# A change to a kernel

A Trainium2 kernel in raw Bass. Each change is traced through the code before it is run; then its result is given, and at the end why.

## The inputs

From the reference program:

~~~python
D_MODEL = 2048
BATCH = 1
SEQ = 256
DEPTH = 1
DEC_BATCH = 1
DEC_SEQ = 64
PAST_LEN = 256
CHUNK = 64
M_HEADS = 8
M_DK = 128
M_DV = 128
F_BIAS = 3.0
A_HEADS = 8
A_KV = 2
A_DH = 128
I_HEADS = 8
I_DH = 64
TOPK_MAX = 256
Q_BLOCK = 128
N_MEM = 256
C_HEADS = 4
C_DH = 256
N_BRANCH = 3
BRANCH_W = 1024
D_FF = 5632
CONV_W = 3
ROPE_THETA = 500000.0
ROPE_FRAC = 4
EPS = 1e-6
NEG = -1e30
IN_SPLITS = (M_HEADS * M_DK, M_HEADS * M_DK, M_HEADS * M_DV, M_HEADS * M_DV, M_HEADS, M_HEADS,
             A_HEADS * A_DH, A_KV * A_DH, A_KV * A_DH, I_HEADS * I_DH, I_DH, I_HEADS,
             C_HEADS * C_DH, N_BRANCH * D_MODEL)
IN_WIDTH = sum(IN_SPLITS)
kernel_name = "hybrid_mlstm_dsa_memxattn_convffn_step"
_drawn_inputs = setup_inputs
def setup_inputs(seed: int = 0) -> dict:
    key = jax.random.key(seed)
    ks = jax.random.split(key, 28)
    f32 = jnp.float32
    def nrm(k, shape, scale=1.0):
        return jax.random.normal(k, shape, f32) * scale
    F2 = 2 * D_FF
    return {
        "x_prompt": nrm(ks[0], (BATCH, SEQ, D_MODEL)),
        "x_sample": nrm(ks[1], (DEC_BATCH, DEC_SEQ, D_MODEL)),
        "mem_prompt": nrm(ks[2], (BATCH, N_MEM, D_MODEL)),
        "cache_dsa_k": nrm(ks[3], (DEPTH, DEC_BATCH, PAST_LEN, A_KV, A_DH)),
        "cache_dsa_v": nrm(ks[4], (DEPTH, DEC_BATCH, PAST_LEN, A_KV, A_DH)),
        "cache_dsa_kidx": nrm(ks[5], (DEPTH, DEC_BATCH, PAST_LEN, I_DH)),
        "state_mlstm_C": nrm(ks[6], (DEPTH, DEC_BATCH, M_HEADS, M_DV, M_DK), M_DK ** -0.5),
        "state_mlstm_n": nrm(ks[7], (DEPTH, DEC_BATCH, M_HEADS, M_DK), M_DK ** -0.5),
        "state_mlstm_m": nrm(ks[8], (DEPTH, DEC_BATCH, M_HEADS)),
        "state_ffn_conv": nrm(ks[9], (DEPTH, DEC_BATCH, CONV_W - 1, F2)),
        "cache_mem_k": nrm(ks[10], (DEPTH, DEC_BATCH, N_MEM, C_HEADS, C_DH)),
        "cache_mem_v": nrm(ks[11], (DEPTH, DEC_BATCH, N_MEM, C_HEADS, C_DH)),
        "g_mix": 1.0 + nrm(ks[12], (DEPTH, D_MODEL), 0.05),
        "w_in": nrm(ks[13], (DEPTH, D_MODEL, IN_WIDTH), D_MODEL ** -0.5),
        "b_igate": nrm(ks[14], (DEPTH, M_HEADS), 0.1),
        "b_fgate": F_BIAS + nrm(ks[15], (DEPTH, M_HEADS), 0.5),
        "w_branch": nrm(ks[16], (DEPTH, N_BRANCH, BRANCH_W, D_MODEL), BRANCH_W ** -0.5),
        "w_out": nrm(ks[17], (DEPTH, D_MODEL, D_MODEL), D_MODEL ** -0.5),
        "g_mem": 1.0 + nrm(ks[18], (DEPTH, D_MODEL), 0.05),
        "w_mem_kv": nrm(ks[19], (DEPTH, D_MODEL, 2 * C_HEADS * C_DH), D_MODEL ** -0.5),
        "g_ffn": 1.0 + nrm(ks[20], (DEPTH, D_MODEL), 0.05),
        "w_up": nrm(ks[21], (DEPTH, D_MODEL, F2), D_MODEL ** -0.5),
        "conv_w": nrm(ks[22], (DEPTH, CONV_W, F2), CONV_W ** -0.5),
        "conv_b": nrm(ks[23], (DEPTH, F2), 0.02),
        "w_down": nrm(ks[24], (DEPTH, D_FF, D_MODEL), D_FF ** -0.5),
        "g_final": 1.0 + nrm(ks[25], (D_MODEL,), 0.05),
    }
def setup_inputs(seed=0):
    import zlib
    import numpy as np
    out = dict(_drawn_inputs(seed))
    spreads = {}
    factors = {'conv_b': 4.487}
    for name, (base, spread) in spreads.items():
        noise = np.random.default_rng([zlib.crc32(name.encode()), seed]).standard_normal(out[name].shape)
        drawn = base * np.exp(spread * noise) if base else spread * noise
        out[name] = __import__('jax').numpy.asarray(drawn.astype(out[name].dtype))
    for name, factor in factors.items():
        out[name] = (out[name] * factor).astype(out[name].dtype)
    return out
~~~

## The kernel

This version passes the check below. Parts that the changes do not touch are left out, as marked.

~~~python
from contextlib import ExitStack, contextmanager
import numpy as np
import concourse.bass as bass
from concourse import mybir
F32 = mybir.dt.float32
F32R = mybir.dt.float32r
ACT = mybir.ActivationFunctionType
ALU = mybir.AluOpType
AX = mybir.AxisListType
ds = bass.ds
P = 128
D = 2048
TP, TS = 256, 64
T = TP + TS
PAST = 256
SS = PAST + TS
CH = 64
NCH = T // CH
KT = D // P
MH, AH, IH, CHD = 8, 8, 8, 4
NMEM = 256
# ... lines 22 to 40 left out
UK = 8
LEAD = 2
U_C, T_C = 0, 0
# ... lines 44 to 52 left out
X_ROWS = (P, P, TS)
KEYS = P + TP
Y_BATCHES = ((0, 0), (0, 1), (1, 0), (1, 1), (2, 0), (2, 1), (0, 2), (0, 3), (1, 2), (1, 3))
X_0, X_2, X_4, X_E = 0, TP, KEYS, KEYS + CH
X_I = X_E
XW = X_I + CH
BRANCHES = (0, 2, 1)
KV_UNITS = [u for n in range(4) for u in (("k", 0, n), ("v", 0, 2 * n), ("k", 1, n), ("v", 0, 2 * n + 1))]
KV_UNITS += [("k", 2, n) for n in range(4)] + [("v", 1, n) for n in range(8)] + [("k", 3, n) for n in range(4)]
KV_LAST = {(kind, h): j for j, (kind, h, n) in enumerate(KV_UNITS)}
U_CQ, T_CQ = len(KV_UNITS), CHD
MEM_SUM, MEM_ROW, X_SUM, X_ROW = 12, 14, 19, 21
WARM = 24
# ... lines 66 to 71 stand in the diff
CW = C_ADM + KEYS
C_FIRST = 384
SWAP128 = [(n + 16) % 32 for n in range(32)]
SWAP64 = [(n + 8) % 16 if n < 16 else n for n in range(32)]
# ... lines 76 to 96 left out
class Steps:
    def __init__(self, eng, sem):
        self.eng, self.sem, self.n, self.base = eng, sem, 0, 0
    def did(self, ins):
        ins.then_inc(self.sem, 1)
        self.n += 1
    def settle(self):
        self.eng.wait_ge(self.sem, self.base + self.n)
# ... lines 105 to 112 left out
class Place:
# ... lines 114 to 121 left out
    def through(self, j):
        return self.lap * RING + (self.u + j + 1 + RING)
    def split(self, j):
        return self.lap * RING + (self.u + j + 1)
    def bank(self, t):
        return (self.t + t) % 2
    def bank_free(self, t):
        return self.pair + ((self.t + t) // 2 + 1)
    def bank_read(self, t):
        return self.pair + ((self.t + t) // 2 + 2)
# ... lines 132 to 134 left out
def layer(nc, a, o):
    with ExitStack() as ctx:
        BASE = (nc.sbuf_base + 63) // 64 * 64
        END = nc.sbuf_usable_end - BASE
        R_RING = 0
        R_XN = R_RING + 3 * RING * UK * P * 4
        R_BC = R_XN + 2 * KT * T * 4
        R_BA = R_BC + 2 * 8 * T * 4
        R_BB = R_BA + 2 * 8 * T * 4
        R_K = R_BB + 2 * 8 * T * 4
        R_S = R_K + CW * 4
        R_W = R_S + 4224
        def at(name, off, shape, dt=F32):
            size = int(np.prod(shape)) * 4
            assert off + size <= END, name
            return nc.alloc_sbuf_tensor_at(name, [P] + shape, dt, offset=BASE + off)
        class Region:
            def __init__(self, off, end):
                self.off, self.end = off, end
            def __call__(self, name, shape, dt=F32):
                t = at(name, self.off, shape, dt)
                self.off += (int(np.prod(shape)) * 4 + 31) // 32 * 32
                assert self.off <= self.end, (name, self.off, self.end)
                return t
# ... lines 159 to 174 left out
        WE = END
        wc = Region(R_W, WE)
        kf = wc("mem_k_features", [CHD, 2, NMEM])
        mv = wc("mem_v_tokens", [CHD, 2, 256])
        minv = wc("mem_inverse_rms", [NMEM])
        mnv = wc("mem_inverse_rms_cols", [2])
        warm = wc("sqrt_table", [2])
        pro = Region(wc.off, WE)
# ... lines 183 to 185 left out
        memT = at("memT", R_XN, [KT, NMEM])
        sums_at = Region(R_XN + KT * NMEM * 4, R_BC)
# ... lines 188 to 190 left out
        nvar = sums_at("norm_var", [3, 4])
        diag = sums_at("inverse_diagonal", [T])
        zeros = at("zeros", R_BC, [3, P], F32R)
        mboth = at("mem_hi_lo", R_BA, [2, KT, NMEM], F32R)
# ... lines 195 to 211 stand in the diff
        rb = Region(R_BB, R_K)
        iqT = rb("index_qT", [4, T + CH])
        ki2 = rb("index_kT", [T])
# ... lines 215 to 230 stand in the diff
        DEs = wa("decays_sample", [P])
        DEi = wa("decays_inter", [2, CH])
        kw = wa("k_weighted", [2, P])
        kws = wa("k_weighted_sample", [2, P])
# ... lines 235 to 241 left out
        top8 = wb("top8", [3, 8])
# ... lines 243 to 283 left out
        psum = [ctx.enter_context(nc.psum_tensor(f"bank{n}", [P, 512], F32)) for n in range(8)]
        G, M = psum[0:2], psum[2:8]
        y_banks = M[0:5] + G
        K_BANKS = ((M[4], M[5]), (M[2], M[3]), (M[0],), (M[4], M[5]))
        def sem(name):
            return ctx.enter_context(nc.semaphore(name))
        tables_in, cache_in, gains_in, ident_in, rows_in = (sem(n) for n in ("tables_in", "cache_in", "gains_in", "identity_in",
                                                                             "rows_in"))
        mem_in, x_in = [sem(f"mem_in{n}") for n in range(4)], [sem(f"x_in{n}") for n in range(4)]
        hi_first, lo_first = (sem(n + "_first") for n in ("w_hi", "w_lo"))
        raw_in = [sem(f"raw_in{n}") for n in range(RING)]
        w_hi, w_lo, w_used = sem("w_hi"), sem("w_lo"), sem("w_used")
        bank_read = [sem("bank_read0"), sem("bank_read1")]
        act_own, dve_own = sem("act_own"), sem("dve_own")
        sp_passed, pool_passed, dve_passed = (sem(n) for n in ("sp_passed", "pool_passed", "dve_passed"))
        mm_hi, mm_lo = (sem("mem_" + n) for n in ("hi", "lo"))
        t_ones, t_zero, t_sq, t_red, t_sum, t_tot, t_inv, t_dg, t_row, x_red, x_sum, p_own = (
            sem(n) for n in ("sqrt_ones", "zeros", "squares", "mem_square_parts", "mem_square_sums", "totals", "inverse_rms", "inverse_diagonal", "inverse_rows",
                             "x_square_parts", "x_square_sums", "pool_own"))
        sums, variances, roots = sem("sums"), sem("variances"), sem("roots")
        n_x, n_hi, n_lo = sem("norm_x"), sem("norm_hi"), sem("norm_lo")
        c_pad, a_pad = sem("c_q_padding"), sem("a_padding")
        t_minv = sem("mem_inverse_row_read")
# ... lines 307 to 312 stand in the diff
            sem("b_" + n) for n in ("v_transposed", "gates_transposed", "v_tokens", "if_rows",
                                    "index_w", "swapped", "roped", "k_out", "v_out"))
        i_lg, i_relu, i_acc, i_key = (sem("i_" + n) for n in ("logits", "relu", "score", "sample_keys"))
        g_0, g_f8, g_l, g_a, g_X, g_xo, g_mo = (sem("g_" + n) for n in ("zeros", "f_rows", "ln", "ig_minus_b", "rows",
                                                                         "rows_out", "m_out"))
        a_dm, a_De, a_s0, a_vn, a_sd, a_tok, a_s1, a_dn, a_hn, a_hT, a_co, a_cn, a_ga, a_hi, a_lo, a_out = (
            sem("a_" + n) for n in ("masked", "decays", "scores", "v_tokens", "decayed", "values", "states", "denominators",
                                    "h_tokens", "h_turned", "C_prompt", "C_sample", "gated", "hi", "lo", "C_out"))
        g_e = sem("g_exp_minus_m")
        a_de, a_ds = [sem(f"a_rows_in{e}") for e in range(2)], sem("a_pair_in")
        a_tri = sem("a_pair_mask")
        r_own, q_sw, q_rope, q_sc, q_nm, q_exp, q_pn, q_pt, q_pT, q_pv, q_hi, q_lo = (
            sem("q_" + n) for n in ("rotating", "swapped", "roped", "scores", "negmax", "exp", "probs",
                                    "transposes", "pT", "values", "hi", "lo"))
        m_sum, m_hi, m_lo = (sem("m_" + n) for n in ("sum", "hi", "lo"))
        f_us, f_ext, f_c0, f_conv, f_th, f_y, f_hi, f_lo, f_rms = (
            sem("f_" + n) for n in ("state", "ext", "tap2", "conv", "tanh", "y", "hi", "lo", "rms"))
        h_sq, h_sum, h_hi, h_lo, h_g, h_last = (sem("h_" + n) for n in ("square", "square_sum", "hi", "lo", "scaled", "last_tile"))
        y_T, y_act, y_dve, y_out, u_out = (
            sem(n) for n in ("y_transposed", "y_tokens_act", "y_tokens_dve", "y_out", "u_out"))
# ... lines 333 to 344 left out
        def kv_stored(eng):
            eng.wait_ge(c_ko, 16 * CHD)
            eng.wait_ge(c_vo, 16 * CHD)
        block = ctx.enter_context(nc.Block())
        @block.sync
        def _(sp):
            def mem_chunk(n):
                sp.dma_start(memT[:, 4 * n:4 * n + 4, :].rearrange("p k t -> p (k t)"),
                             a["memT"][:, n * 4 * NMEM:(n + 1) * 4 * NMEM]).then_inc(mem_in[n], 16)
# ... lines 354 to 364 left out
            def load(pl, j, src, n=UK):
                sp.wait_ge(w_lo, pl.free(j))
                sp.sem_inc(sp_passed, 1)
# ... lines 368 to 433 left out
        def _(pe):
            pe.sem_inc(w_used, RING)
            pe.sem_inc(c_pv, 2)
            def multiply(pl, t, units, n, m=P, parts=None, each=None, c0=0, between=None):
                b = pl.bank(t)
                pe.wait_ge(bank_read[b], pl.bank_free(t))
                out = G[b][0:m, c0:n]
                for un, (j, hi, lo, k0, nk) in enumerate(units):
# ... lines 442 to 445 left out
                    pe.wait_ge(w_lo, pl.through(j))
# ... lines 447 to 454 left out
                    last.then_inc(w_used, 1)
            def tile_x(pl, t, j, each=None, c0=0):
                multiply(pl, t, [(j, xhi, xlo, 0, UK), (j + 1, xhi, xlo, UK, UK)], T, each=each, c0=c0)
            def k_unit(pl, head, j, un):
                h, l = v_units(whi, pl.slot(j)), v_units(wlo, pl.slot(j))
                for k in range(4):
                    k_ = 4 * un + k
                    if j == 0 and k == 2:
                        pe.wait_ge(w_lo, pl.through(0))
# ... lines 464 to 477 left out
                last.then_inc(w_used, 1)
            def v_unit(pl, j, un):
                h, l = (w[:, pl.slot(j), :, :].rearrange("p (k four) c -> p k (four c)", four=4) for w in (whi, wlo))
                pe.wait_ge(w_hi, pl.split(j))
                for k in range(2):
                    k_ = 2 * un + k
                    for m in range(2):
                        tok = slice(m * P, m * P + P)
                        pe.matmul(G[m][:, :], mhi[:, k_, tok], h[:, k, :], start=k_ == 0, stop=False)
                        pe.matmul(G[m][:, :], mlo[:, k_, tok], h[:, k, :], start=False, stop=False)
                    if k == 0:
                        pe.wait_ge(w_lo, pl.through(j))
                    for m in range(2):
                        last = pe.matmul(G[m][:, :], mhi[:, k_, m * P:m * P + P], l[:, k, :], start=False, stop=k_ == KT - 1)
                last.then_inc(w_used, 1)
            def turn(out, in_):
                return pe.transpose(out, in_, ident[0:in_.shape[0], 0:in_.shape[0]])
            def mm(out, lhsT, rhs, first=True, last=True):
                return pe.matmul(out, lhsT, rhs, start=first, stop=last)
            def square_sums(n, starts):
                pe.wait_ge(ident_in, 16)
                pe.wait_ge(x_sum if n else t_sum, 1)
                for u, t in enumerate(starts):
                    last = mm(M[n][:, u:u + 1], sq_sum[:, n, t:t + P], K[:, C_ONE:C_ONE + 1])
                last.then_inc(t_tot, 1)
            def inverse_rows(n, width):
# ... lines 504 to 519 stand in the diff
                for m in range(2):
                    b = M[5] if m == 0 else M[0]
                    for t in range(2):
                        turn(b[:, t * P:t * P + P], c_p[:, t, m * P:m * P + P])
# ... lines 524 to 540 stand in the diff
            pe.wait_ge(t_zero, 1)
            for n in range(WARM):
                pe.matmul(M[5][:, 0:NMEM], zeros[:, 0, :], zeros[:, 1:3, :].rearrange("p k c -> p (k c)"), start=True, stop=True)
            for j, (kind, h, un) in enumerate(KV_UNITS):
                if j == MEM_SUM:
                    square_sums(0, (0, P))
                if j == MEM_ROW:
                    inverse_rows(0, NMEM)
# ... lines 549 to 552 left out
                if kind == "v" and un == 0:
                    for m in range(2):
                        pe.wait_ge(bank_read[m], plc.bank_free(2 * h + m))
                if kind == "k" and h == 2 and un == 0:
                    pe.wait_ge(t_minv, 1)
                if kind == "k" and h == 3 and un == 0:
                    pe.wait_ge(c_kf, 1)
                if kind == "k":
                    pe.wait_ge(*((w_lo, plc.through(j)) if j else (lo_first, 1)))
# ... lines 562 to 569 left out
            for t in range(9):
# ... lines 571 to 573 left out
                if t == 4:
                    pe.wait_ge(c_lo, 2 * CHD + 2)
# ... lines 576 to 587 left out
                if t >= 5:
# ... lines 589 to 592 left out
                    for e in range(2):
                        q = 64 * e
                        mm(M[3 + e][:, 0:P], iqT[q:q + 64, n, 0:P], ki2[q:q + 64, 0:P])
                        mm(M[3 + e][:, P:KEYS], iqT[q:q + 64, n, P:TP], ki2[q:q + 64, 0:TP]).then_inc(i_lg, 1)
# ... lines 597 to 599 left out
                    for e in range(2):
                        q, b = 64 * e, M[(5, 0)[e]]
                        mm(b[:, 0:SS], iqT[q:q + 64, n, TP:TP + P], kis[q:q + 64, :]).then_inc(i_lg, 1)
            def head(i, e):
                return place(U_A + 8 * e, T_A + 4 * e, i, 16, 8)
            def a_scores(pl, i, e):
# ... lines 606 to 608 left out
                pe.wait_ge(bank_read[pl.bank(1)], pl.bank_read(1))
                pe.wait_ge(bank_read[pl.bank(2)], pl.bank_read(2))
# ... lines 611 to 765 left out
            for g in range(GROUPS):
# ... lines 767 to 772 left out
                for part in range(2):
                    for e in range(2):
                        b = pl.bank(e)
                        if part == 0:
                            pe.wait_ge(bank_read[b], pl.bank_free(e))
# ... lines 778 to 780 left out
                        pe.wait_ge(w_lo, pl.through(j))
# ... lines 782 to 788 left out
                        last.then_inc(w_used, 1)
# ... lines 790 to 794 left out
            def y_turns(n0, n1):
                for n in range(n0, n1):
# ... lines 797 to 800 left out
                    elif n >= 5:
                        pe.wait_ge(bank_read[n - 5], pl.bank_read((n - 5 - pl.bank(0)) % 2))
# ... lines 803 to 816 left out
        def _(act):
            act.dma_start(gcols[:, :, :].rearrange("p g k -> p (g k)"), a["gain_cols"]).then_inc(gains_in, 16)
            act.sem_inc(f_us, 1)
            act.sem_inc(bank_read[0], 1)
            act.sem_inc(bank_read[1], 1)
            def split(pl, *units):
                for j in units:
                    j += LEAD
                    act.wait_ge(raw_in[pl.slot(j)], pl.loads(j))
                    act.wait_ge(w_used, pl.free(j))
                    act.copy(whi[:, pl.slot(j), :, :], raw[:, pl.slot(j), :, :]).then_inc(w_hi, 1)
            def read_tile(pl, t, j, out, m=P, n=T, func=ACT.Copy, scale=1.0, bias=None):
                act.wait_ge(w_used, pl.through(j))
                kw_ = {} if bias is None else {"bias": bias}
                b = pl.bank(t)
                act.activation(out, G[b][0:m, 0:n], func, scale=scale, **kw_).then_inc(bank_read[b], 1)
# ... lines 833 to 848 left out
            def x_hi(q):
                act.wait_ge(n_x, q + 1)
                act.copy(xhi[:, 2 * q:2 * q + 2, :], xsc[:, q % 2, :, :]).then_inc(n_hi, 1)
# ... lines 852 to 855 left out
            for n in range(2):
                act.copy(whi[:, pl.slot(0), 4 * n:4 * n + 4, :], raw[:, pl.slot(0), 4 * n:4 * n + 4, :])\
# ... lines 858 to 867 left out
            def c_exps(h):
                act.wait_ge(c_nm, h + 1)
                for u in range(2):
                    act.activation(c_p[:, u, :], M[1][:, u * NMEM:(u + 1) * NMEM], ACT.Exp, scale=1.0 / 16,
                                   bias=c_st[:, 1, u:u + 1], accum_out=c_st[:, 2, u:u + 1])
                act.activation(c_p[:, 2, :], M[2][:, 0:NMEM], ACT.Exp, scale=1.0 / 16,
# ... lines 874 to 880 stand in the diff
                    act.copy(bhi[2][:, h * 2 + d, :], M[3 + d][:, 0:T]).then_inc(c_hi, 1)
            def v_tokens(p):
                act.wait_ge(t_inv, 1)
                act.wait_ge(w_used, pl.through(KV_LAST["v", p]))
                for m in range(2):
                    act.activation(mv[:, 2 * p:2 * p + 2, m, :], G[m][:, :].rearrange("p (h c) -> p h c", h=2), ACT.Identity,
                                   scale=mnv[:, m:m + 1]).then_inc(bank_read[m], 1)
                for m in range(2):
                    act.wait_ge(bank_read[m], pl.bank_read(2 * p + m))
                act.sem_inc(c_mvn, 2)
# ... lines 891 to 900 left out
            for j in range(U_CQ):
                split(pl, j)
                for f in after.get(j, ()):
                    f()
# ... lines 905 to 914 stand in the diff
            act.wait_ge(rows_in, 48)
            def relus(n):
                for e in range(2):
                    act.wait_ge(i_lg, 4 * n + e + 1)
# ... lines 919 to 921 left out
                for e in range(2):
# ... lines 923 to 925 left out
                    act.activation(rls[0:TS, e, :], M[(5, 0)[e]][0:TS, 0:SS], ACT.Relu, scale=0.125).then_inc(i_relu, 1)
            pl = place(U_B, T_B)
            for t in range(9):
                split(pl, 2 * t, 2 * t + 1)
                b = pl.bank(t)
                if 1 <= t < 7:
                    act.wait_ge(w_used, pl.through(2 * t + 1))
                if 1 <= t < 5:
                    act.copy(iqT[:, t - 1, CH:T], G[b][:, CH:T]).then_inc(bank_read[b], 1)
                elif 5 <= t < 7:
                    act.copy(kTp[:, t - 5, :], G[b][:, 0:TP])
                    act.copy(kTs[:, t - 5, PAST:SS], G[b][:, TP:T]).then_inc(bank_read[b], 1)
# ... lines 938 to 968 left out
            def a_tokens(h):
                act.wait_ge(a_s0, h + 1)
                n = 3 if h % 2 else 2
                act.copy(vt[:, 0:n, 0:P], M[1][:, 0:n * P].rearrange("p (s v) -> p s v", s=n)).then_inc(a_vn, 1)
            def a_states(h, stored):
# ... lines 974 to 976 left out
                act.copy(co[:, 0, 0:P + 1], M[3][:, 0:P + 1]).then_inc(a_co, 1)
# ... lines 978 to 989 left out
            def read_head(pl, i, t, e, n, func=ACT.Copy, scale=1.0):
                act.wait_ge(w_used, pl.through(2 * t + 1))
                b = pl.bank(t)
                act.activation(a_prompt(e, n), G[b][:, 0:TP], func, scale=scale)
                act.activation(a_sample(i, n)[:, e * CH:e * CH + CH], G[b][:, TP:T], func, scale=scale).then_inc(bank_read[b], 1)
            def a_head(i, h, e, lo, stored):
                pl = head(i, e)
                for t in range(4):
                    split(pl, 2 * t, 2 * t + 1)
                    if t == 0:
                        if h is not None:
                            a_exps(h, 1 - e)
                        if lo is not None:
                            act.wait_ge(a_lo, lo)
# ... lines 1004 to 1006 left out
                        else:
# ... lines 1008 to 1011 left out
                            act.copy(vns[0:TS, :], M[1][0:TS, 0:256]).then_inc(b_v, 1)
# ... lines 1013 to 1187 left out
        def _(dve):
# ... lines 1189 to 1201 left out
            def read_tile(pl, t, j, out, m=P, n=T):
                dve.wait_ge(w_used, pl.through(j))
                b = pl.bank(t)
                dve.tensor_copy(out, G[b][0:m, 0:n]).then_inc(bank_read[b], 1)
            def lo_part(out, x, hi, done):
                dve.tensor_tensor(out, x, f32(hi), ALU.subtract).then_inc(done, 1)
# ... lines 1208 to 1222 left out
            def square_part(n):
# ... lines 1224 to 1227 left out
                dve.tensor_tensor(sq_part[:, n, 0:NMEM], x[:, 0:NMEM], x[:, NMEM:512], ALU.add).then_inc(t_red, 1)
            def square_sum():
# ... lines 1230 to 1232 left out
                dve.tensor_tensor(sq_sum[:, 0, 0:NMEM], sq_part[:, 0, 0:NMEM], sq_part[:, 1, 0:NMEM], ALU.add).then_inc(t_sum, 1)
# ... lines 1234 to 1248 left out
            def inverse_row(n, out, width):
# ... lines 1250 to 1252 left out
                if n == 0:
                    dve.sem_inc(t_minv, 1)
            def k_features(h):
                dve.wait_ge(w_used, pl.through(KV_LAST["k", h]))
                if len(K_BANKS[h]) == 1:
                    for e in range(2):
                        last = dve.tensor_tensor(kf[:, h, e, :], K_BANKS[h][0][:, e * NMEM:e * NMEM + NMEM], minv[:, :], ALU.mult)
                    last.then_inc(c_kf, 1)
# ... lines 1261 to 1270 left out
                last.then_inc(c_kf, 1)
            def x_scaled(q):
                if q >= 2:
                    dve.wait_ge(n_lo, q - 1)
# ... lines 1275 to 1283 left out
            for n in range(2):
                dve.wait_ge(w_hi if n else hi_first, 1)
                u = slice(4 * n, 4 * n + 4)
# ... lines 1287 to 1292 left out
            def c_softmax(h):
                dve.wait_ge(c_sc, h + 1)
                dve.tensor_reduce(c_st[:, 0, 0:2], M[1][:, :].rearrange("p (u m) -> p u m", u=2), AX.X, ALU.max)
                own.did(dve.tensor_reduce(c_st[:, 0, 2:3], M[2][:, 0:NMEM], AX.X, ALU.max))
# ... lines 1297 to 1299 left out
                own.did(dve.reciprocal(c_st[:, 3, 0:3], c_st[:, 2, 0:3]))
                own.settle()
                for u in range(3):
                    last = dve.tensor_scalar(c_p[:, u, :], c_p[:, u, :], c_st[:, 3, u:u + 1], None, ALU.mult)
# ... lines 1304 to 1310 stand in the diff
                    lo_part(blo[2][:, h * 2 + d, :], M[3 + d][:, 0:T], bhi[2][:, h * 2 + d, :], c_lo)
            after = {0: (lambda: square_part(0),), 1: (lambda: mem_los(2), lambda: mem_los(3)), 2: (lambda: square_part(1),),
                     4: (lambda: mem_los(4), lambda: mem_los(5)), 6: (lambda: square_part(2),),
                     8: (lambda: mem_los(6), lambda: mem_los(7)), 9: (lambda: square_part(3), square_sum),
                     12: (lambda: inverse_columns(0, (P, P)),), 14: (lambda: inverse_row(0, minv, NMEM),),
                     15: (lambda: k_features(0),), 16: (lambda: k_features(1),),
                     19: (lambda: inverse_columns(1, (P, P, TS)),), 20: (lambda: k_features(2),),
# ... lines 1318 to 1321 left out
            for j in range(U_CQ):
                split(pl, j)
                for f in after.get(j, ()):
                    f()
# ... lines 1326 to 1335 stand in the diff
            dve.wait_ge(rows_in, 48)
            def m_rows():
                dve.wait_ge(g_l, 1)
                dve.wait_ge(g_0, 1)
# ... lines 1340 to 1344 left out
            parts = ((0, X_0, 0, TP), (1, X_0 + CH, CH, TP), (0, X_2, P, TP), (1, X_2 + CH, P + CH, TP), (0, X_4, TP, T))
# ... lines 1346 to 1350 left out
            def a_rows():
                for half, x, t0, t1 in parts:
                    last = dve.tensor_tensor(arow[0:MH, t0:t0 + CH], g_i[0:MH, t0:t0 + CH], xr[0:MH, half, x:x + CH],
                                             ALU.subtract)
                own.did(last)
                dve.sem_inc(dve_passed, 1)
# ... lines 1357 to 1360 left out
                dve.sem_inc(g_a, 1)
# ... lines 1362 to 1371 left out
            def accs(n):
# ... lines 1373 to 1383 left out
                for e in range(2):
# ... lines 1385 to 1387 left out
                    if h == 0:
                        dve.tensor_scalar(score[2], rls[0:TS, e, :], w, None, ALU.mult).then_inc(i_acc, 1)
# ... lines 1390 to 1393 left out
            def swap(n, out, in_, mask):
                if n >= 2:
                    dve.wait_ge(b_rp, n - 1)
                for dst, src in zip(out, in_):
                    last = dve.stream_shuffle(dst, src, mask)
                last.then_inc(b_sw, 1)
            pl = place(U_B, T_B)
            for t in range(9):
                split(pl, 2 * t, 2 * t + 1)
                b = pl.bank(t)
                if t == 0:
                    dve.wait_ge(w_used, pl.through(1))
                    own.did(dve.tensor_copy(ifw[0:32, :], G[b][0:32, 0:T]))
                    dve.tensor_copy(ki2[64:P, :], G[b][64:P, 0:T])
                    own.did(dve.tensor_copy(ki2[0:64, :], G[b][64:P, 0:T]))
                    own.settle()
# ... lines 1410 to 1418 stand in the diff
                    swap(n + 1, [rt[:, (n + 1) % 2, CH:T]], [iqT[:, n, CH:T]], SWAP64)
                if t == 2:
                    m_rows()
                if t == 3:
# ... lines 1423 to 1425 left out
                if t == 5:
# ... lines 1427 to 1429 left out
                    own.did(dve.tensor_scalar(iw[0:TS, 2, :], M[2][0:TS, 80:88], IH ** -0.5, None, ALU.mult))
                    own.settle()
                    dve.sem_inc(b_iw, 1)
# ... lines 1433 to 1440 left out
                if 6 <= t < 8:
                    j = t - 6
                    r = rt[0:32, (j + 5) % 2, :]
                    dve.wait_ge(bank_read[pl.bank(j + 5)], pl.bank_read(j + 5))
# ... lines 1445 to 1449 left out
            def select(*us):
# ... lines 1451 to 1453 left out
                dve.sem_inc(dve_passed, 1)
# ... lines 1455 to 1514 left out
            def a_head(pl, i, h, e, rounds, stored):
                before = None if isinstance(h, int) and h == 0 else h - 1
                for t in range(4):
# ... lines 1518 to 1520 left out
                    if t == 1:
                        dve.wait_ge(w_used, pl.through(3))
# ... lines 1523 to 1575 left out
            def q_los(i):
                dve.wait_ge(q_hi, i + 1)
                lo, hi = blo[1][:, 2 * i:2 * i + 2, :], f32(bhi[1][:, 2 * i:2 * i + 2, :])
# ... lines 1579 to 1603 left out
            def merge_tiles(i, stages):
                pl = place(U_G, T_G, i, 36, 24)
                for n in range(4):
# ... lines 1607 to 1611 left out
                    for m, b in enumerate(BRANCHES):
# ... lines 1613 to 1619 left out
                        bank = pl.bank(t)
# ... lines 1621 to 1744 left out
            dve.wait_ge(w_used, pl.through(3))
            b = pl.bank(1)
            for u in range(3):
                t = slice(u * P, u * P + X_ROWS[u])
                dve.tensor_tensor(hT[:, KT - 1, t], hT[:, KT - 1, t], G[b][:, t], ALU.add).then_inc(h_last, 1)
            dve.wait_ge(h_last, 3)
            dve.sem_inc(bank_read[b], 1)
# ... lines 1752 to 1754 left out
            dve.sem_inc(f_rms, 2)
            for n in range(1, len(Y_BATCHES), 2):
# ... lines 1757 to 1762 left out
                if n == 1:
                    dve.tensor_copy(fnv[TS:P, 2, 2:3], fnv[0:TS, 2, 2:3]).then_inc(f_rms, 1)
        @block.gpsimd
        def _(pool):
            def wait(s_, value):
                pool.wait_ge(s_, value)
                pool.sem_inc(pool_passed, 1)
            def k_load(h):
                if h:
                    pool.wait_ge(c_sc, h)
                pool.dma_start(ckT[:, :, :].rearrange("p d m -> p (d m)"), a["cache_mem_kT"][h]).then_inc(c_ck, 16)
            def v_load(h):
                if h:
                    pool.wait_ge(c_pv, 2 * h + 2)
                pool.dma_start(cv[:, :, :].rearrange("p m c -> p (m c)"), a["cache_mem_v"][h]).then_inc(c_cv, 16)
            def k_store(h):
                pool.wait_ge(c_kf, h + 1)
                pool.dma_start(o["p_mem_k"][h], kf[:, h, :, :].rearrange("p d m -> p (d m)")).then_inc(c_ko, 16)
            def v_store(h):
                pool.wait_ge(c_mvn, h + 1)
                pool.dma_start(o["p_mem_v"][h], mv[:, h, :, :].rearrange("p m c -> p (m c)")).then_inc(c_vo, 16)
            def x_square_part(c):
# ... lines 1785 to 1795 left out
                else:
                    pool.sem_inc(p_own, 1)
                if c < 3:
                    pool.wait_ge(p_own, 2 * c + 2)
            for c in range(4):
                x_square_part(c)
            k_store(0)
            v_store(0)
# ... lines 1804 to 1810 stand in the diff
            pool.dma_start(kTs[:, :, 0:PAST], a["cache_dsa_kT"]).then_inc(cache_in, 16)
            for h in range(2, CHD):
                k_store(h)
                v_store(h)
            plc = place(U_C, T_C)
            pool.wait_ge(c_mvn, CHD)
            pool.wait_ge(c_kf, CHD)
            for n in range(2):
                pool.dma_start(kis[64 * n:64 * n + 64, 0:PAST], a["cache_dsa_kidxT"]).then_inc(cache_in, 16)
# ... lines 1820 to 1825 stand in the diff
            pool.memset(iqT[:, :, 0:CH], 0.0).then_inc(g_0, 1)
            pool.wait_ge(tables_in, 16)
            cos64, sin64 = K[:, C_COS64:C_COS64 + T], K[:, C_SIN64:C_SIN64 + T]
            cos128, sin128 = K[0:32, C_COS128:C_COS128 + T], K[0:32, C_SIN128:C_SIN128 + T]
            def rope(n, swapped, parts, cos, sin, done):
                own = 2 * n + 2
                pool.tensor_tensor(swapped, swapped, sin, ALU.mult).then_inc(r_own, 1)
                for x, lo, hi in parts:
                    last = pool.tensor_tensor(x, x, cos[:, lo:hi], ALU.mult)
                last.then_inc(r_own, 1)
                pool.wait_ge(r_own, own)
                for x, lo, hi in parts:
                    last = pool.tensor_tensor(x, x, swapped[:, lo:hi], ALU.add)
                last.then_inc(done, 1)
            pool.wait_ge(b_sw, 1)
            rope(0, rt[:, 0, :], [(ki2[:, :], 0, T)], cos64, sin64, b_rp)
            pool.wait_ge(b_rp, 1)
            pool.tensor_copy(kis[:, PAST:SS], ki2[:, TP:T]).then_inc(i_key, 1)
# ... lines 1844 to 1861 left out
            def pair_load(h):
                for e in range(2):
                    r = slice(e * CH, e * CH + CH)
                    pool.dma_start(DEs[r, r], gates[ds(h + e, 1), 0, X_4:X_E].broadcast_to([CH, CH])).then_inc(a_ds, 16)
                    pool.dma_start(DEi[:, e, :], gates[ds(h + e, 1), 0, X_I:XW].broadcast_to([P, CH])).then_inc(a_ds, 16)
# ... lines 1867 to 1877 left out
            pool.wait_ge(c_lo, 2 * CHD + 2)
# ... lines 1879 to 1896 left out
            pool.dma_start(o["s_k"], kTs[:, :, PAST:SS]).then_inc(b_kio, 16)
            pool.dma_start(o["kidx"], ki2[0:64, :]).then_inc(b_kio, 16)
# ... lines 1899 to 1983 left out
~~~

## The check

Each version is built for the chip and then run in the instruction-level simulator with its race detector on. The run must end, and the outputs must be finite and agree with the reference within bounds. A version can fail by a data race, a semaphore race, a deadlock, NaN or inf, wrong values, a read of memory that it has not written, or a refusal by the build. The simulator fills memory that was never written with NaN and refuses most reads of bytes that still belong to an earlier tile.

## Change 1, to the kernel above

~~~diff
--- before.py
+++ after.py
@@ -66,6 +66,7 @@
 C_SLOTS = {2: (("scores", 0),), 3: (("probs", 0),), 4: (("values", 0), ("scores", 1)), 5: (("probs", 1),),
            6: (("values", 1), ("scores", 2)), 7: (("probs", 2),), 8: (("values", 2), ("scores", 3)), 9: (("probs", 3),),
            10: (("values", 3),)}
+C_V_SPLITS = {2: 0, 3: 1, 5: 2, 7: 3}
 C_ID, C_ONE, C_TRI = 0, 128, 256
 C_COS128, C_SIN128, C_COS64, C_SIN64 = (384 + n * T for n in range(4))
 C_ADM = 384 + 4 * T
@@ -195,17 +196,20 @@
         mhi, mlo = mboth[:, 0, :, :], mboth[:, 1, :, :]
         ckT = wc("cache_mem_kT", [2, NMEM])
         cv = wc("cache_mem_v_head", [2, 256])
-        cq_all = wc("c_q_features", [2, 2, T + CH])
-        cq = cq_all[:, :, :, 0:T]
+        cqhi = wc("c_q_hi", [2, 2, TP], F32R)
+        cqs = wc("c_q_sample", [2, 2, P])
         c_st = wc("c_stats", [4, 4])
         R_WB = R_W + 29632
         assert wc.off <= R_WB
         wb = Region(R_WB, WE)
+        kTs = wb("kT_sample", [2, SS])
+        cvB = wb("cache_v", [2, 256])
+        mvs = Region(wb.off, WE)
+        mvhi, mvlo = (mvs("mem_v_" + n, [2, 2, 256], F32R) for n in ("hi", "lo"))
+        cqlo = mvs("c_q_lo", [2, 2, TP], F32R)
         kTp = wb("kT_prompt", [2, TP])
-        kTs = wb("kT_sample", [2, SS])
         vnp = wb("v_prompt", [2, 256])
         vns = wb("v_new", [256])
-        cvB = wb("cache_v", [2, 256])
         iw = wb("index_weights", [3, IH])
         acol = wb("ig_minus_b_cols", [3, MH])
         msk = wb("mask_bias", [KEYS + SS])
@@ -215,16 +219,20 @@
         kis = rb("index_kT_sample", [SS])
         c_p = at("c_probs", rb.off, [3, NMEM])
         rlp = rb("relu_prompt", [2, KEYS])
-        c_pT = at("c_probsT", rb.off, [2, T])
+        c_pThi = at("c_probsT_hi", rb.off, [2, TP], F32R)
+        c_pTs = at("c_probsT_sample", rb.off + 2 * TP * 4, [2, TS])
         rls = rb("relu_sample", [2, SS])
         xr = rb("gate_rows", [2, XW])
         ra = Region(R_BA, R_BB)
+        kfhi, kflo = (at("mem_k_" + n, R_BA + i * CHD * 2 * NMEM * 4, [CHD, 2, NMEM], F32R) for i, n in enumerate(("hi", "lo")))
         vraw = ra("vT_raw", [2, T])
         ifw = ra("if_iw_raw", [T])
         fsh = ra("f_shifted", [T])
         rt = ra("rope_swapped", [2, T])
         g_i, g_f, g_1, lf = (ra(n, [T]) for n in ("gate_i", "gate_f", "gate_tmp", "log_f"))
         mrow, arow, zrow = ra("m_rows", [T + CH]), ra("ig_minus_b", [T + CH]), ra("zeros", [T])
+        assert ra.off <= R_BB - 2 * TP * 4
+        c_pTlo = at("c_probsT_lo", R_BB - 2 * TP * 4, [2, TP], F32R)
         wa = Region(R_W, R_WB)
         a_all = wa("a_features", [2, 4 * TP + 4 * P])
         DE = wa("decays", [2, KEYS])
@@ -307,6 +315,7 @@
         hT_in, hT_rest = sem("hT_in"), sem("hT_rest")
         c_kf, c_ck, c_cv, c_mvn, c_ko, c_vo = (sem("c_" + n) for n in (
             "k_features", "cache_k", "cache_v", "v_tokens", "k_out", "v_out"))
+        c_kh, c_kl, c_vh, c_vl, c_qh, c_ql = (sem("c_" + n) for n in ("k_hi", "k_lo", "v_hi", "v_lo", "q_hi", "q_lo"))
         c_sc, c_nm, c_exp, c_pn, c_pt, c_pTa, c_pTd, c_pv, c_hi, c_lo = (sem("c_" + n) for n in (
             "scores", "negmax", "exp", "probs", "transposes", "pT_act", "pT_dve", "values", "hi", "lo"))
         b_vx, b_gx, b_v, b_if, b_iw, b_sw, b_rp, b_kio, b_vo = (
@@ -504,16 +513,18 @@
                 pe.wait_ge(t_dg, n + 1)
                 mm(M[n][:, 0:width], K[:, C_ONE:C_ONE + P], diag[:, 0:width]).then_inc(t_row, 1)
             def c_scores(h):
-                pe.wait_ge(c_kf, CHD)
+                pe.wait_ge(c_kl, h + 1)
                 pe.wait_ge(c_ck, h * 16 + 16)
-                for n in (T_CQ + 2 * h, T_CQ + 2 * h + 1):
-                    pe.wait_ge(bank_read[plc.bank(n)], plc.bank_read(n))
+                pe.wait_ge(c_ql, 2 * h + 2)
                 for t in range(2):
+                    tok, out = slice(t * P, t * P + P), M[1][:, t * NMEM:(t + 1) * NMEM]
                     for d in range(2):
-                        mm(M[1][:, t * NMEM:(t + 1) * NMEM], cq[:, h % 2, d, t * P:t * P + P], kf[:, h, d, :], d == 0, d == 1)
+                        mm(out, cqhi[:, h % 2, d, tok], kfhi[:, h, d, :], d == 0, False)
+                        mm(out, cqhi[:, h % 2, d, tok], kflo[:, h, d, :], False, False)
+                        mm(out, cqlo[:, h % 2, d, tok], kfhi[:, h, d, :], False, d == 1)
                 pe.wait_ge(c_pad, 1)
                 for d in range(2):
-                    last = mm(M[2][:, 0:NMEM], cq_all[:, h % 2, d, TP:TP + P], ckT[:, d, :], d == 0, d == 1)
+                    last = mm(M[2][:, 0:NMEM], cqs[:, h % 2, d, :], ckT[:, d, :], d == 0, d == 1)
                 last.then_inc(c_sc, 1)
             def c_probsT(h):
                 pe.wait_ge(c_pn, h + 1)
@@ -524,17 +535,20 @@
                     last = turn(b[:, TP:TP + P], c_p[:, 2, m * P:m * P + P])
                 last.then_inc(c_pt, 1)
             def c_values(h):
-                pe.wait_ge(c_pTa, h + 1)
-                pe.wait_ge(c_pTd, h + 1)
-                pe.wait_ge(c_mvn, h + 1)
+                pe.wait_ge(c_pTa, 3 * h + 3)
+                pe.wait_ge(c_pTd, 2 * h + 2)
+                pe.wait_ge(c_vl, h + 1)
                 pe.wait_ge(c_cv, h * 16 + 16)
                 pe.wait_ge(c_lo, h * 2 + 2)
                 for d in range(2):
                     b = M[3 + d]
+                    c = slice(d * P, d * P + P)
                     for m in range(2):
-                        mm(b[:, 0:TP], mv[:, h, m, d * P:d * P + P], c_pT[:, m, 0:TP], m == 0, m == 1)
+                        mm(b[:, 0:TP], mvhi[:, h % 2, m, c], c_pThi[:, m, :], m == 0, False)
+                        mm(b[:, 0:TP], mvhi[:, h % 2, m, c], c_pTlo[:, m, :], False, False)
+                        mm(b[:, 0:TP], mvlo[:, h % 2, m, c], c_pThi[:, m, :], False, m == 1)
                     for m in range(2):
-                        last = mm(b[:, TP:T], cv[:, m, d * P:d * P + P], c_pT[:, m, TP:T], m == 0, m == 1)
+                        last = mm(b[:, TP:T], cv[:, m, c], c_pTs[:, m, :], m == 0, m == 1)
                     last.then_inc(c_pv, 1)
             plc = place(U_C, T_C)
             stages = {"scores": c_scores, "probs": c_probsT, "values": c_values}
@@ -874,7 +888,25 @@
                                bias=c_st[:, 1, 2:3], accum_out=c_st[:, 2, 2:3]).then_inc(c_exp, 1)
             def c_pT0(h):
                 act.wait_ge(c_pt, h + 1)
-                act.copy(c_pT[:, 0, :], M[5][:, 0:T]).then_inc(c_pTa, 1)
+                act.copy(c_pThi[:, 1, :], M[0][:, 0:TP]).then_inc(c_pTa, 1)
+                act.copy(c_pThi[:, 0, :], M[5][:, 0:TP]).then_inc(c_pTa, 1)
+                act.copy(c_pTs[:, 0, :], M[5][:, TP:T]).then_inc(c_pTa, 1)
+            def c_k_hi(h):
+                act.wait_ge(c_kf, h + 1)
+                act.wait_ge(w_used, pl.through(U_CQ - 1))
+                act.copy(kfhi[:, h, :, :], kf[:, h, :, :]).then_inc(c_kh, 1)
+            def c_v_hi(h):
+                act.wait_ge(c_mvn, h + 1)
+                act.wait_ge(n_lo, UK)
+                if h >= 2:
+                    act.wait_ge(c_pv, 2 * h - 2)
+                act.copy(mvhi[:, h % 2, :, :], mv[:, h, :, :]).then_inc(c_vh, 1)
+            def c_q_hi(n):
+                h, d = n // 2, n % 2
+                if h >= 2:
+                    act.wait_ge(c_sc, h - 1)
+                act.wait_ge(w_used, pl.through(U_CQ + 2 * n + 1))
+                act.copy(cqhi[:, h % 2, d, :], G[pl.bank(T_CQ + n)][:, 0:TP]).then_inc(c_qh, 1)
             def c_his(h):
                 for d in range(2):
                     act.wait_ge(c_pv, h * 2 + (d + 3))
@@ -905,10 +937,11 @@
             for n in range(2 * CHD):
                 h = n // 2
                 split(pl, U_CQ + 2 * n, U_CQ + 2 * n + 1)
-                if n % 2 == 0:
-                    if h >= 2:
-                        act.wait_ge(c_sc, h - 1)
-                    read_tile(pl, T_CQ + n, U_CQ + 2 * n + 1, cq[:, h % 2, 0, :])
+                if n < CHD:
+                    c_k_hi(n)
+                if n in C_V_SPLITS:
+                    c_v_hi(C_V_SPLITS[n])
+                c_q_hi(n)
                 for name, h in C_SLOTS.get(n, ()):
                     stages[name](h)
             act.wait_ge(tables_in, 16)
@@ -1304,7 +1337,26 @@
                 last.then_inc(c_pn, 1)
             def c_pT1(h):
                 dve.wait_ge(c_pt, h + 1)
-                dve.tensor_copy(c_pT[:, 1, :], M[0][:, 0:T]).then_inc(c_pTd, 1)
+                dve.wait_ge(c_pTa, 3 * h + 1)
+                lo_part(c_pTlo[:, 1, :], M[0][:, 0:TP], c_pThi[:, 1, :], c_pTd)
+                dve.tensor_copy(c_pTs[:, 1, :], M[0][:, TP:T])
+                dve.wait_ge(c_pTa, 3 * h + 3)
+                lo_part(c_pTlo[:, 0, :], M[5][:, 0:TP], c_pThi[:, 0, :], c_pTd)
+            def c_k_lo(h):
+                dve.wait_ge(c_kh, h + 1)
+                lo_part(kflo[:, h, :, :], kf[:, h, :, :], kfhi[:, h, :, :], c_kl)
+            def c_v_lo(h):
+                dve.wait_ge(c_vh, h + 1)
+                lo_part(mvlo[:, h % 2, :, :], mv[:, h, :, :], mvhi[:, h % 2, :, :], c_vl)
+            def c_q_lo(n):
+                h, d, b = n // 2, n % 2, pl.bank(T_CQ + n)
+                if h >= 2:
+                    dve.wait_ge(c_sc, h - 1)
+                dve.wait_ge(c_qh, n + 1)
+                dve.tensor_copy(cqs[:, h % 2, d, 0:TS], G[b][:, TP:T])
+                lo_part(cqlo[:, h % 2, d, :], G[b][:, 0:TP], cqhi[:, h % 2, d, :], c_ql)
+                dve.wait_ge(c_ql, n + 1)
+                dve.sem_inc(bank_read[b], 1)
             def c_los(h):
                 for d in range(2):
                     dve.wait_ge(c_hi, h * 2 + (d + 1))
@@ -1326,10 +1378,11 @@
             for n in range(2 * CHD):
                 h = n // 2
                 split(pl, U_CQ + 2 * n, U_CQ + 2 * n + 1)
-                if n % 2:
-                    if h >= 2:
-                        dve.wait_ge(c_sc, h - 1)
-                    read_tile(pl, T_CQ + n, U_CQ + 2 * n + 1, cq[:, h % 2, 1, :])
+                if n < CHD:
+                    c_k_lo(n)
+                if n in C_V_SPLITS:
+                    c_v_lo(C_V_SPLITS[n])
+                c_q_lo(n)
                 for name, h in C_SLOTS.get(n, ()):
                     stages[name](h)
             dve.wait_ge(tables_in, 16)
@@ -1410,9 +1463,11 @@
                     dve.sem_inc(bank_read[b], 1)
                     dve.sem_inc(b_if, 1)
                     dve.stream_shuffle(fsh[0:32, :], ifw[0:32, :], SHIFT8).then_inc(g_f8, 1)
-                    swap(0, [rt[:, 0, :]], [ki2[:, :]], SWAP64)
                 for name, h in C_SLOTS.get(2 * CHD + t, ()):
                     stages[name](h)
+                if t == 0:
+                    dve.wait_ge(c_sc, CHD)
+                    swap(0, [rt[:, 0, :]], [ki2[:, :]], SWAP64)
                 if 2 <= t < 6:
                     n = t - 2
                     dve.wait_ge(bank_read[pl.bank(n + 1)], pl.bank_read(n + 1))
@@ -1804,7 +1859,7 @@
             k_store(1)
             v_store(1)
             pool.wait_ge(n_lo, UK)
-            pool.memset(cq_all[:, :, :, T:T + CH], 0.0).then_inc(c_pad, 1)
+            pool.memset(cqs[:, :, :, TS:P], 0.0).then_inc(c_pad, 1)
             k_load(0)
             v_load(0)
             pool.dma_start(cvB[:, :, :], a["cache_dsa_v"][0, 0].rearrange("(u p) j d -> p u (j d)", p=P)).then_inc(cache_in, 16)
@@ -1820,6 +1875,7 @@
             for h in range(1, CHD):
                 k_load(h)
                 v_load(h)
+            pool.wait_ge(c_sc, CHD)
             pool.memset(zrow[0:MH, :], 0.0)
             pool.memset(xr[0:MH, :, :], 0.0)
             pool.memset(iqT[:, :, T:T + CH], 0.0)
~~~

### Trace

Step 1. Hunks in order.
- `C_V_SPLITS` names the slots that split V heads.
- `cq_all` becomes `cqhi` and `cqs`. `kTs` and `cvB` move to the front of `wb`; `mvhi`, `mvlo`, `cqlo` alias what follows.
- `c_pT` becomes `c_pThi`, `c_pTs`, `c_pTlo`. `kfhi` and `kflo` lie over `R_BA`.
- Six semaphores are added.
- PE `c_scores` and `c_values` become three-term F32R products with new waits.
- ACT gains `c_k_hi`, `c_v_hi`, `c_q_hi`; `c_pT0` has three copies.
- DVE gains the lo halves and frees both G banks; `swap(0, ...)` moves behind a `c_sc` wait.
- Pool pads `cqs` and waits `c_sc` before its memsets.

Step 2. Space. `cqhi` takes 2·2·256·4 = 4096 bytes and `cqs` 2048, equal to the old 6144. The `wc` sum is 8192+8192+1024+32+32+2048+2048+4096+2048+64 = 27776, below 29632. In `ra`, `zrow` ends at 17152; `c_pTlo` occupies 18432 to 20480, so its assertion holds. `kfhi` covers 0 to 8192 and `kflo` 8192 to 16384, disjoint from `c_pTlo`. The aliases in `wb` end 4608+12288 = 16896 bytes after `R_WB`; the total for `WE` cannot be formed.

Step 3. Do the K splits overwrite live data? `mboth` also starts at `R_BA`. `c_k_hi` has `act.wait_ge(w_used, pl.through(U_CQ - 1))`, after the last KV unit on PE, so `mhi` and `mlo` are finished. `c_k_lo` follows `c_kh`. Scores for head 0 wait `c_kl` 1, head 3 waits 4; `c_k_lo(3)` is at n=3 while the scores stage is slot 8.

Step 4. Removing `pe.wait_ge(c_kf, CHD)` also drops a guard on the K banks. Scores write M[2], read by `k_features(1)`. That call is DVE work at j=16, and `c_ql` 2 comes from DVE after that loop; FIFO order covers it. M[4] and M[5] for head 3 are written later by `c_probsT`/`c_values`, behind `c_pn` from DVE. The call of `k_features(3)` is in omitted lines.

Step 5. Q tiles. T_CQ=4, so n=0 uses bank 0 and n=1 bank 1. ACT copies the tile and raises `c_qh`; DVE waits `c_qh` n+1 before touching that bank, so the two readers never meet. DVE copies `cqs`, subtracts, waits `c_ql` n+1, then increments `bank_read`. Bank 0's count now changes from ACT to DVE: could increments race? The next tile on a bank is written only after PE's `bank_free` wait, so each increment causally follows the previous. For n=4, both engines wait `c_sc` 1 before reusing head slot 0; for n=6, `c_sc` 2. Scores 0 and 1 stand in slots 2 and 4, before those tiles' reads are needed, so no cycle appears.

Step 6. The pad: Pool writes `cqs[:, :, :, TS:P]`, DVE writes 0:64, PE waits `c_pad` and `c_ql`. All 128 columns are defined. Old prologue bytes are protected for Pool by `n_lo` UK; for ACT, the finished x tile needs all of xhi and xlo.

Step 7. V slots. `c_v_hi` for h=2 waits `c_pv` 2·2-2 = 2, but PE begins with `pe.sem_inc(c_pv, 2)`. That wait is met at once; h=3 waits 4, meaning only head 0 is done. Does head 2 overwrite `mvhi` slot 0 before `c_values(0)` reads it? Split 2 runs at n=5. In slot 4 ACT has the values stage for head 0, and `c_his(0)` waits `h*2 + (d+3)` = 3 and 4, which is both increments of `c_values(0)` above the initial 2. Split 3 runs at n=7, after slot 6's `c_his(1)` waits 5 and 6. The weak count is covered by ACT program order, provided the omitted stage table maps values to `c_his`. DVE writes `mvlo` only after `c_vh`. Values for heads 0 to 3 occur in slots 4, 6, 8, 10; splits in 2, 3, 5, 7, so `c_vl` is available in time.

Step 8. Probabilities. ACT reads M[0] first (`c_pTa` 3h+1), then M[5] twice (3h+3). DVE enters M[0] after 3h+1 and M[5] after 3h+3: ACT and DVE are on different banks. The PSUM page of the Trainium skill makes even two reads of one bank a collision, so this order matters and is present. `c_pTs[:, 1]` lacks its own increment, but the next DVE subtraction reports after it in the strict FIFO; PE waits `c_pTd` 2h+2, and the last `lo_part` is that increment. Reuse for h+1 follows `c_his(h)` and `c_los(h)`.

Step 9. Matmuls. Every F32R product has F32R on both sides; sample products have F32 on both. For d=0 the first has start, the last of d=1 has stop; V follows likewise. The hi·hi, hi·lo, lo·hi terms are all present. Successive groups in one bank are sequential, and finished data survives a later start, since only bits clear.

Step 10. Phase B over `kfhi`. At t=0 DVE writes `ifw` at 2560 to 3840 (head 1) and `fsh` at 3840 to 5120 (heads 1 and 2). `w_used` of B's first tile follows scores 1 and 2 (slots 4 and 6) in PE order. `rt[:, 0]` spans 5120 to 6400 and touches head 3; `dve.wait_ge(c_sc, CHD)` closes that. DVE's own `c_softmax(3)` needs the same value, so no new deadlock. Pool's memset of `zrow` (15872 onward, over `kflo` head 3) waits `c_sc` 4, after `v_load(3)` whose `c_pv` 8 is values(2), in slot 8; PE needs nothing later from Pool there. `mrow` and `arow` are written at t=2 and t=4. `g_i` starts at 7680, in head 3; its writer is omitted.

Step 11. Phase B over `mvhi`, `mvlo`, `cqlo`. `kTp` is written at t=5, `iw` at t=5, scores from t≥5; values 3 is in slot 10, t=2, and ACT and DVE both pass its handshake there. The writer of `msk` is not shown.

Step 12. No printed line fails. The riskiest access is `mvhi` reuse in step 7, where the wait is too small but `c_his` one slot earlier orders it. Remaining doubt lies in the omitted writers of `g_i` and `msk`, where a race would be the likely failure. A pass is expected.

Verdict before the run: it passes the check (chance of passing: 77 in 100).

### Result

The version passed the check. It also gave the right result on a Trainium2 chip.

## Why change 1 passed

A near version failed with a data race:

~~~text
RaceCondition: Single-core race (core 0)
WRITE(rope_swapped_113) without proper synchronization with prior op READ(mem_k_hi_108) which is PE instruction #1054, but this WRITE is only synchronized with PE instructions through #1035.
Prior Instruction I-2705 :  PE Matmult out=[dt.float32@bank3_set:[[512, 128], [1, 256]]] in=[dt.float32r@mem_k_hi_108_set+1536:[[2048, 128], [1, 256]], dt.float32r@c_q_lo_92_set+512:[[1024, 128], [1, 128]]] start_tensor_calc=False stop_tensor_calc=False tile_size=(128, 128) tile_position=(0, 0) 
[cut]
~~~

From that version to this one:

~~~diff
--- before.py
+++ after.py
@@ -1464,7 +1464,9 @@
                     dve.sem_inc(b_if, 1)
                     dve.stream_shuffle(fsh[0:32, :], ifw[0:32, :], SHIFT8).then_inc(g_f8, 1)
-                    swap(0, [rt[:, 0, :]], [ki2[:, :]], SWAP64)
                 for name, h in C_SLOTS.get(2 * CHD + t, ()):
                     stages[name](h)
+                if t == 0:
+                    dve.wait_ge(c_sc, CHD)
+                    swap(0, [rt[:, 0, :]], [ki2[:, :]], SWAP64)
                 if 2 <= t < 6:
                     n = t - 2
~~~

The risky place is the new overlay. `kfhi` starts at `R_BA` and covers bytes 0 to 8192 of it, and `rt` takes 5120 to 7680 of the same region. `rt[:, 0, :]` is 5120 to 6400, over heads 2 and 3 of `kfhi`.

Head 3 is read late: `C_SLOTS[8]` holds `("scores", 3)`, and slot 8 is `t == 0` of the next phase. There DVE's `dve.wait_ge(w_used, pl.through(1))` covers the first projection tile, not `c_scores(3)`.

The near version issued `swap(0, [rt[:, 0, :]], ...)` before the stage loop. Its message names the pair: the write of `rope_swapped` against PE #1054, a read of `mem_k_hi` at +1536 elements, byte 6144, the start of head 3, while DVE was synchronized only through #1035. The other operand, `c_q_lo` at +512, is the odd head slot, so the read is the `cqlo` times `kfhi` product of `c_scores(3)`.

Here `dve.wait_ge(c_sc, CHD)` stands before the swap. `c_scores` increments `c_sc` on its last matmul, and the PE page of the Trainium skill says matmuls complete in program order, so value 4 means all reads of `kfhi` are done. In the kernel before the change the scores read `kf`, outside `R_BA`. Rule, from code and message: a reuse by another engine must be ordered after the last reader, here by the wait on `c_sc`.

The trace in hindsight. The forecast was right. Step 10 decided it: it placed `rt[:, 0]` at 5120 to 6400, over head 3 of `kfhi`, and closed it with `dve.wait_ge(c_sc, CHD)`, the wait whose absence the near version shows. Step 7 rested on the omitted stage table, step 4 on the omitted call of `k_features(3)`. The `arow` time in step 10 rested on omitted lines. The pass settles that no race was found over `g_i` and `msk`, and that the unformed total for `WE` fits.

To carry over. When operands are moved onto a region that a later phase reuses, compute the byte ranges and order each later writer behind the last reader, by that reader's semaphore or another wait that covers it, especially where a pipelined stage runs on into that phase.
